# A change to a kernel

A Trainium2 kernel in raw Bass. Each change is traced through the code before it is run; then its result is given, and at the end why.

## The inputs

From the reference program:

~~~python
D_MODEL = 1024
BATCH = 1
SEQ = 256
DEPTH = 2
CHUNK = 64
Q_BLOCK = 128
D_SSM = 512
SSM_GROUP = 16
N_GROUPS = D_SSM // SSM_GROUP
STATE = 64
N_HEADS = 8
HEAD_DIM = 64
D_ATTN = N_HEADS * HEAD_DIM
IDX_HEADS = 8
IDX_DIM = 32
TOPK_MAX = 256
IDX_SCALE = (IDX_HEADS ** -0.5) * (IDX_DIM ** -0.5)
ATTN_SCALE = HEAD_DIM ** -0.5
N_BUCKETS = 32
MAX_DIST = 128
D_FF = 2816
N_BRANCH = 2
IN_SIZES = (D_SSM, D_ATTN, D_ATTN, D_ATTN, IDX_HEADS * IDX_DIM, IDX_DIM, IDX_HEADS, D_MODEL, D_MODEL)
D_IN = sum(IN_SIZES)
ALPHA = (2 * DEPTH) ** 0.25
BETA = (8 * DEPTH) ** -0.25
LN_EPS = 1e-5
kernel_name = "hybrid_s5_dsa_macaron_deepnorm"
_drawn_inputs = setup_inputs
def setup_inputs(seed: int = 0) -> dict:
    key = jax.random.key(seed)
    ks = jax.random.split(key, 24)
    nrm = lambda k, shape, scale: jax.random.normal(k, shape, jnp.float32) * scale
    L_ = DEPTH
    lam_im0 = jnp.pi * jnp.arange(STATE, dtype=jnp.float32)
    return {
        "x": nrm(ks[0], (BATCH, SEQ, D_MODEL), 1.0),
        "ffn1_w_up": nrm(ks[1], (L_, D_MODEL, 2 * D_FF), D_MODEL ** -0.5),
        "ffn1_w_down": nrm(ks[2], (L_, D_FF, D_MODEL), BETA * D_FF ** -0.5),
        "ln1_g": 1.0 + nrm(ks[3], (L_, D_MODEL), 0.02),
        "ln1_b": nrm(ks[4], (L_, D_MODEL), 0.02),
        "w_in": nrm(ks[5], (L_, D_MODEL, D_IN), D_MODEL ** -0.5),
        "ssm_lam_re": -0.5 + nrm(ks[6], (L_, N_GROUPS, STATE), 0.01),
        "ssm_lam_im": lam_im0 + nrm(ks[7], (L_, N_GROUPS, STATE), 0.01),
        "ssm_log_dt": jax.random.uniform(ks[8], (L_, N_GROUPS), jnp.float32,
                                         math.log(1e-3), math.log(1e-1)),
        "ssm_b_re": nrm(ks[9], (L_, N_GROUPS, STATE, SSM_GROUP), (2 * SSM_GROUP) ** -0.5),
        "ssm_b_im": nrm(ks[10], (L_, N_GROUPS, STATE, SSM_GROUP), (2 * SSM_GROUP) ** -0.5),
        "ssm_c_re": nrm(ks[11], (L_, N_GROUPS, SSM_GROUP, STATE), STATE ** -0.5),
        "ssm_c_im": nrm(ks[12], (L_, N_GROUPS, SSM_GROUP, STATE), STATE ** -0.5),
        "ssm_d": nrm(ks[13], (L_, D_SSM), 1.0),
        "ssm_w_glu": nrm(ks[14], (L_, D_SSM, D_SSM), D_SSM ** -0.5),
        "w_branch": nrm(ks[15], (L_, N_BRANCH, D_SSM, D_MODEL), BETA * D_SSM ** -0.5),
        "w_out": nrm(ks[16], (L_, D_MODEL, D_MODEL), BETA * D_MODEL ** -0.5),
        "ln2_g": 1.0 + nrm(ks[17], (L_, D_MODEL), 0.02),
        "ln2_b": nrm(ks[18], (L_, D_MODEL), 0.02),
        "ffn2_w_up": nrm(ks[19], (L_, D_MODEL, 2 * D_FF), D_MODEL ** -0.5),
        "ffn2_w_down": nrm(ks[20], (L_, D_FF, D_MODEL), BETA * D_FF ** -0.5),
        "ln3_g": 1.0 + nrm(ks[21], (L_, D_MODEL), 0.02),
        "ln3_b": nrm(ks[22], (L_, D_MODEL), 0.02),
        "rel_bias": nrm(ks[23], (N_BUCKETS, N_HEADS), 0.5),
    }
def setup_inputs(seed=0):
    import zlib
    import numpy as np
    out = dict(_drawn_inputs(seed))
    spreads = {}
    factors = {'ssm_lam_re': 64.0,
     'ssm_lam_im': 64.0,
     'ssm_log_dt': 64.0,
     'ssm_b_re': 64.0,
     'ssm_b_im': 64.0,
     'ssm_c_re': 64.0,
     'ssm_c_im': 64.0,
     'ssm_w_glu': 3.725,
     'rel_bias': 4.518}
    for name, (base, spread) in spreads.items():
        noise = np.random.default_rng([zlib.crc32(name.encode()), seed]).standard_normal(out[name].shape)
        drawn = base * np.exp(spread * noise) if base else spread * noise
        out[name] = __import__('jax').numpy.asarray(drawn.astype(out[name].dtype))
    for name, factor in factors.items():
        out[name] = (out[name] * factor).astype(out[name].dtype)
    return out
~~~

## The kernel

This version passes the check below. Parts that the changes do not touch are left out, as marked.

~~~python
import math
from contextlib import ExitStack
import concourse.bass as bass
from concourse import mybir
F32 = mybir.dt.float32
F32R = mybir.dt.float32r
BF16 = mybir.dt.bfloat16
ALU = mybir.AluOpType
ACT = mybir.ActivationFunctionType
P = 128
SEQ = 256
D = 1024
DEPTH = 2
D_FF = 2816
# ... lines 15 to 32 left out
NT = SEQ // P
KT = D // P
CW = 256
NC_UP = D_FF // CW
HK = D_FF // P
NJ = N_GROUPS // 2
NQ = D_SSM // P
HALF = SEQ // 2
QW = 1024
RAW = 4
RING = 8
UP_Q = 4 * NC_UP
# ... lines 45 to 51 left out
OUT_Q = KT
MIX_Q = PROJ_Q + 2 * BRANCH_Q + GLU_Q + OUT_Q
MIX0 = FFN_Q
FFN2_0 = MIX0 + MIX_Q
LAYER_Q = FFN2_0 + FFN_Q
GLU0 = MIX0 + PROJ_Q
BRA0 = GLU0 + GLU_Q
BRS0 = BRA0 + BRANCH_Q
# ... lines 60 to 65 stand in the diff
IDX_AT = [(2, 1, 1), (2, 1, 3), (3, 0, 2)]
OUT_AT = [(5, 1, 1), (6, 0, 1), (7, 1, 1), (8, 0, 1)]
ATT_C = 6
SCORES_AT, TRANSPOSE_AT, VALUES_AT = 3, 7, 8
LAST_VALUES_AT = 22
# ... lines 71 to 80 left out
KEYS = [P, SEQ]
# ... lines 82 to 86 left out
def build(nc, A, out):
    sem = nc.alloc_semaphore
    def sb(name, shape, dt=F32):
        return nc.alloc_sbuf_tensor(name, shape, dt)
    raw = sb("raw", [P, RAW, QW])
    ring_at = (nc.sbuf_base + 31) // 32 * 32
# ... lines 93 to 100 stand in the diff
    y_hl = nc.alloc_sbuf_tensor_at("y_hl", [P, 2, NQ, SEQ], F32R, offset=tab_at)
    ys_hl = nc.alloc_sbuf_tensor_at("ys_hl", [P, 2, NQ, SEQ], F32R, offset=tab_at + 4 * NJ * HALF)
    y_h, y_l, ys_h, ys_l = y_hl[:, 0], y_hl[:, 1], ys_hl[:, 0], ys_hl[:, 1]
    b_t = sb("b_t", [P, 4, NQ, P])
    c_t = sb("c_t", [P, 4, NJ, 32])
    k0_t = sb("k0_t", [P, NQ, P])
    ident = sb("ident", [P, P])
    ident_bf = sb("ident_bf", [P, P], BF16)
    cst = sb("cst", [P, 16])
    spare = sb("spare", [P, 4])
    started = sb("started", [P, 3])
    stats = sb("stats", [P, NT, 2, 6])
    end_stats = sb("end_stats", [P, 4, 6])
    mean_var = sb("mean_var", [P, NT, 2])
    var_eps = sb("var_eps", [P, NT, 1])
    rstd = sb("rstd", [P, NT, 1])
    small = sb("small", [P, 24, NJ])
    d_col = sb("d_col", [P, NQ])
    wi = sb("wi", [P, NT, IDX_HEADS])
    max8 = sb("max8", [P, 8])
    neg_max = sb("neg_max", [P, COMBOS])
    row_sum = sb("row_sum", [P, COMBOS])
    inv_sum = sb("inv_sum", [P, COMBOS])
# ... lines 124 to 126 left out
    at = [arena]
    def place(name, shape, dt=F32, size=4):
        t = nc.alloc_sbuf_tensor_at(name, shape, dt, offset=at[0])
# ... lines 130 to 135 left out
    hh = place("hh", [P, HK, SEQ], F32R)
    hl_at = at[0]
    hl = place("hl", [P, HK, SEQ], F32R)
    x_cols = nc.alloc_sbuf_tensor_at("x_cols", [P, NT, 2, 512], F32, offset=hl_at + 4 * SEQ * (HK - KT))
    silu = place("silu", [P, NT, CW])
# ... lines 141 to 147 left out
    at[0] = affine_at
    bias_sb = place("bias_sb", [N_HEADS, 2 * SEQ])
    bias_tab = place("bias_tab", [N_HEADS, N_BUCKETS])
    at[0] = arena
# ... lines 152 to 157 left out
    at[0] = qk_at
    ya_h = place("ya_h", [P, 4, SEQ], F32R)
    ya_l = place("ya_l", [P, 4, SEQ], F32R)
    qi_t = place("qi_t", [P, 2, SEQ])
    ki_t = place("ki_t", [P, SEQ])
    stg_at = at[0]
    bias_g = place("bias_g", [P, 2, 3 * P])
    at[0] = stg_at
    affine_mix = place("affine_mix", [P, 2, D])
    at[0] = stg_at
    stg = place("stg", [P, 2, NT, 512])
    score = place("score", [P, NT, SEQ])
    mask = place("mask", [P, 3 * P], BF16, 2)
    relu_at = at[0]
    relu = place("relu", [P, 5, SEQ])
    at[0] = relu_at
    prob = place("prob", [P, 2, 3 * P])
    prob_t = place("prob_t", [P, 2, 3, P])
    ssm_at = at[0]
# ... lines 177 to 179 left out
    at[0] = ssm_at
    glu = place("glu", [P, NQ, SEQ])
    ps = nc.alloc_psum_tensor("ps", [P, 8, 512], F32)
    bias_rows = nc.dram_tensor("bias_rows", (N_HEADS, 512), F32, kind="Internal").ap()
    raw_landed = [sem(f"raw_landed{i}") for i in range(RAW)]
    xt_landed = [sem(f"xt_landed{i}") for i in range(2 * NT)]
    x_landed = [sem(f"x_landed{i}") for i in range(NT)]
    g_landed = [sem(f"g_landed{i}") for i in range(2)]
    S = {}
# ... lines 189 to 203 stand in the diff
    def tok(i):
        return slice(i * P, (i + 1) * P)
    def f32(ap):
        return ap.bitcast(F32)
    def used(s):
        return START + s
    def first(l):
        return l * LAYER_Q
    def mix(l, s):
        return l * LAYER_Q + s
    def width(s):
        r = s % LAYER_Q
        return 2 * PROJ[(r - MIX0) // 4][2] if MIX0 <= r < GLU0 else QW
# ... lines 217 to 234 stand in the diff
        else:
            eng.wait_ge(S["pe_used"], used(tile(l, c) + 4))
    def wait_acc(eng, n, s_end, t, half):
        if t == 1 and half == 1:
            eng.wait_ge(S["pe_used"], used(s_end))
        else:
            eng.wait_ge(S["acc_done"], 3 * n + 2 * t + half + 1)
    def xt_part(stage, i, half):
        return part(stage, i, half) - 2 * NT
    def x_cols_half(i, half):
        return x_cols[:, i, half, :].rearrange("p (k n) -> p k n", n=P)
    def xt_half(i, half):
        return ps[:, XT[i] + half, :].rearrange("p (k n) -> p k n", n=P)
# ... lines 248 to 256 left out
    with block:
        @block.sync
        def _(sp):
            def load(passed, s, pairs):
                if s >= RAW:
                    sp.wait_ge(S["split_done"], used(s - RAW + 1) + passed)
# ... lines 263 to 266 left out
            def up_chunk(l, i, s, w, c, tiles=range(4)):
                for q in tiles:
                    dst = raw[:, (s + q) % RAW, :].rearrange("p (t g n) -> p t g n", t=2, g=2)
                    load(RING * i, s + q, [(dst[:, :, g], w[l, :, 2 * q:2 * q + 2, g, c, :]) for g in range(2)])
# ... lines 271 to 283 left out
            def ffn(l, which, n, s0):
                w_up = A[f"ffn{which}_w_up"].rearrange("l (t p) (g c n) -> l p t g c n", p=P, g=2, c=NC_UP)
                w_dn = A[f"ffn{which}_w_down"].rearrange("l (k p) (h n) -> l k p h n", p=P, h=2)
                for c in range(PEEL):
                    if n == 0 and c == 0:
# ... lines 289 to 294 left out
                        sp.dma_start(ident[:, :], A["ident"]).then_inc(S["ident_landed"], 16)
# ... lines 296 to 336 left out
            for half in range(2):
                cols = slice(512 * half, 512 * half + 512)
# ... lines 339 to 345 left out
        def _(act):
            def split_hi(i, s):
                w = width(s)
                act.wait_ge(raw_landed[s % RAW], 32 * (2 * i + s // RAW + 1))
                if s >= RING:
                    act.wait_ge(S["pe_used"], used(s - RING + 1) + RING * i)
                nc.scalar.copy(whi[:, s % RING, 0:w], raw[:, s % RAW, 0:w]).then_inc(S["hi_done"], 1)
            def splits(s, n=4):
                for q in range(n):
                    split_hi(0, s + q)
            def x_hi(t, i, halves=range(2)):
                for half in halves:
# ... lines 358 to 379 stand in the diff
            def prepare_b(l, q):
                act.wait_ge(S["bt_done"], NQ * l + q + 1)
                nc.scalar.copy(b_t[:, :, q, :], ps[:, 0, :].rearrange("p (v n) -> p v n", v=4)
                               ).then_inc(S["bt_ready"], 1)
            def transition(stage, s, l=None):
                splits(s, 4)
                x_hi(stage, 0)
                splits(s + 4, 4)
                if l is not None:
# ... lines 389 to 405 stand in the diff
                    prepare_b(prep, NQ - 1)
            def proj_read(l, c, t):
                wait_proj(act, l, c, t)
                name, col, w = PROJ[c]
                src = ps[:, proj_bank(c, t), :]
                ins = None
                if name == "u":
                    ins = nc.scalar.copy(stg[:, c % 2, t, :], src)
                elif name == "idx":
                    nh = IDX_HEADS * IDX_DIM
                    nc.scalar.copy(stg[:, c % 2, t, 0:nh], src[:, 0:nh])
                    nc.scalar.copy(stg[:, c % 2, t, nh:nh + P].rearrange("p (r n) -> p r n", r=4),
                                   src[:, nh:nh + IDX_DIM].unsqueeze(1).to_broadcast([P, 4, IDX_DIM]))
                    ins = nc.scalar.mul(wi[:, t, :], src[:, nh + IDX_DIM:w], IDX_SCALE)
                elif name == "v":
                    ins = nc.scalar.copy(v_sb[:, t, :], src)
# ... lines 422 to 447 left out
            def bu_copy(l, half):
                act.wait_ge(S["bu_done"], 2 * l + half + 1)
                for q in (2 * half, 2 * half + 1):
                    at = (q % 2) * SEQ
                    src = ps[:, BU:BU + 4, at:at + SEQ].rearrange("p r (v n) -> p v r n", v=2)
                    nc.scalar.copy(turned_in(q), src).then_inc(S["bu_read"], 1)
            def relu_read(l, n):
# ... lines 455 to 461 left out
                for hd in heads:
                    at = hd // 4 * P if n == 0 else 0
# ... lines 464 to 506 left out
            def ya_hi(l, p):
                act.wait_ge(S["pv_done"], N_PAIRS * l + p + 1)
                nc.scalar.copy(ya_h[:, p, :], ps[:, PV, 0:SEQ]).then_inc(S["yah_done"], 1)
            def load_table(func):
                nc.scalar.activation(started[:, 2:3], started[:, 0:1], func)
            def mixer(l):
# ... lines 513 to 540 left out
                def gelu(g):
# ... lines 542 to 546 left out
                    nc.scalar.copy(y_h[:, cols, :], u_t[:, cols, :]).then_inc(S["yh_done"], 1)
# ... lines 548 to 574 left out
                for g in range(2):
                    if g == 0:
                        act.wait_ge(S["gm_done"], l + 1)
                    else:
                        act.wait_ge(S["pe_used"], used(mix(l, GLU0 + GLU_Q)))
# ... lines 580 to 588 left out
                def m_hi(t):
                    act.wait_ge(S["mt_done"], NT * l + t + 1)
                    nc.scalar.mul(xh[:, :, tok(t)], merged_view(t), 0.5).then_inc(S["mh_done"], 1)
# ... lines 592 to 603 left out
            nc.scalar.copy(whi[:, 0, 0:512], raw[:, 0, 0:512]).then_inc(S["first_hi"], 1)
            act.wait_ge(raw_landed[0], 32)
            nc.scalar.copy(whi[:, 0, 512:1024], raw[:, 0, 512:1024]).then_inc(S["hi_done"], 1)
# ... lines 607 to 612 left out
            for l in range(DEPTH):
                ffn(2 * l, first(l), 0 if l == 0 else None)
# ... lines 615 to 618 left out
                if following is not None:
                    transition(3 * following, first(following))
        @block.tensor
        def _(pe):
# ... lines 623 to 626 left out
            def w(ring, s, a, b):
                return ring[:, s % RING, a:b]
            def wait_split(s, i=0):
                pe.wait_ge(S["split_done"], used(s + 1) + RING * i)
            def x_transpose(stage, i, halves=range(2)):
                for half in halves:
                    pe.wait_ge(S["tok_ready"], ready(stage, i, half))
                    for k in range(4 * half, 4 * half + 4):
# ... lines 635 to 655 stand in the diff
                        k = 2 * q + kk
                        a, b2 = kk * 512, kk * 512 + 512
                        ins = split_mm(ps[:, 2 * b + t, :], xh[:, k, tok(t)], xl[:, k, tok(t)],
                                       w(whi, s + q, a, b2), w(wlo, s + q, a, b2), k == 0, k == KT - 1)
                    if t == 1:
                        ins.then_inc(S["pe_used"], 1)
                    if q == 1 and between is not None:
# ... lines 663 to 671 stand in the diff
                    return nc.tensor.matmul(ps[:, t, :], a[:, k, tok(t)], w(ring, q, at, at + 512),
                                            start=start, stop=stop)
                pe.wait_ge(S["xh_done"], part(0, 0, 0))
                pe.wait_ge(S["first_hi"], 1)
                product(xh, whi, 0, 0, 0, start=True)
                pe.wait_ge(S["x_ready"], part(0, 0, 0))
                product(xl, whi, 0, 0, 0)
                pe.wait_ge(S["first_lo"], 1)
                product(xh, wlo, 0, 0, 0)
                pe.wait_ge(S["hi_done"], 1)
                product(xh, whi, 0, 1, 0)
                product(xl, whi, 0, 1, 0)
                wait_split(0)
                product(xh, wlo, 0, 1, 0)
                pe.wait_ge(S["xh_done"], part(0, 1, 0))
                for k in range(2):
                    product(xh, whi, 0, k, 1, start=k == 0)
                    product(xh, wlo, 0, k, 1)
                pe.wait_ge(S["x_ready"], part(0, 1, 0))
                for k in range(2):
                    ins = product(xl, whi, 0, k, 1)
                ins.then_inc(S["pe_used"], 1)
                for q in range(1, 4):
                    for t in range(NT):
# ... lines 696 to 698 left out
                        for k in (2 * q, 2 * q + 1):
                            for a in (xh, xl):
                                product(a, whi, q, k, t)
                        if t == 0:
                            wait_split(q)
                        for k in (2 * q, 2 * q + 1):
                            ins = product(xh, wlo, q, k, t, stop=k == KT - 1)
                        if t == 1:
                            ins.then_inc(S["pe_used"], 1)
# ... lines 708 to 722 stand in the diff
                                   w(whi, s, n * 512, n * 512 + 512), w(wlo, s, n * 512, n * 512 + 512),
                                   k == 0, k == last)
                return ins
            def last_tiles(s, k0, n, t, ah, al):
                for half in range(2):
                    cols = slice(half * 512, half * 512 + 512)
                    for k in range(k0, n):
                        if t == 0 and half == 0:
                            wait_split(s + k)
                        ins = split_mm(ps[:, ACC[t] + half, :], ah[:, k, tok(t)], al[:, k, tok(t)],
                                       whi[:, (s + k) % RING, cols], wlo[:, (s + k) % RING, cols], k == 0, k == n - 1)
                        if t == 1 and half == 1:
                            ins.then_inc(S["pe_used"], 1)
                    if t == 0 or half == 0:
                        ins.then_inc(S["acc_done"], 1)
            def late_pass(f, s, k0, n, ah, al, stage, prep):
                for k in range(k0, n - LAST_K):
                    if k % 2 == 0:
                        pe.wait_ge(S["h_split"], steps(f, k // 2) + 1)
                    wait_split(s + k)
                    wide_k(s + k, k, 0, ah, al, ACC[0], n - 1)
                if prep is not None:
                    prepare_quarter(prep, f, NQ - 1)
                pe.wait_ge(S["h_split"], steps(f, NC_UP - 1) + 1)
                last_tiles(s, n - LAST_K, n, 0, ah, al)
                for k in range(k0, n - (END_K if stage is None else LAST_K)):
# ... lines 749 to 754 stand in the diff
                    end_tiles(s, n - END_K, n, ah, al)
            def end_tiles(s, k0, n, ah, al):
                def piece(bank, a, b, tiles, start=False):
                    at = a % 512 if bank else 0
                    for k in tiles:
                        ins = split_mm(ps[:, bank, at:at + b - a], ah[:, k, tok(1)], al[:, k, tok(1)],
                                       whi[:, (s + k) % RING, a:b], wlo[:, (s + k) % RING, a:b],
                                       start and k == tiles[0], k == n - 1)
                        if bank == 0 or b - a == 512 and k >= n - END_K and k < n - LAST_K and a == 512:
                            ins.then_inc(S["pe_used"], 1)
                    return ins
                piece(ACC[1], 0, 512, range(k0, n)).then_inc(S["acc_done"], 1)
                piece(ACC[1] + 1, 512, 1024, range(k0, n - LAST_K))
                piece(ACC[1] + 1, 512, 768, range(n - LAST_K, n)).then_inc(S["rest_done"], 1)
                piece(0, 768, 1024, range(n - LAST_K, n), True)
# ... lines 770 to 776 stand in the diff
                    pe.wait_ge(S["k0_ready"], NQ * l + q)
                for v in range(4):
                    ins = nc.tensor.transpose(ps[:, 0, v * P:v * P + P], b_bar[:, v, :], ident[:, :])
                ins.then_inc(S["bt_done"], 1)
                for r in range(4):
# ... lines 782 to 784 left out
                    ins = nc.tensor.matmul(o, b_bar[:, 1, 32 * r:32 * r + 32], c_t[:, 1, j, :],
                                           start=False, stop=True)
                ins.then_inc(S["k0_done"], 1)
            def ffn(f, stage, s0, following, prep):
                if f == 0:
# ... lines 790 to 803 stand in the diff
                        pe.wait_ge(S["h_split"], steps(f, k // 2) + 1)
                    wait_split(s + k)
# ... lines 806 to 813 stand in the diff
            def proj_transpose(l, c):
                for t in range(NT):
                    pe.wait_ge(S["proj_read"], 2 * NPROJ * l + 2 * c + t + 1)
                    if c > 0:
                        pe.wait_ge(S["pt_read"], 4 * l + 2 * (c - 1) + t + 1)
                    for k in range(3 if c == 1 else 4):
                        ins = nc.tensor.transpose(ps[:, PT + t, k * P:k * P + P],
                                                  stg[:, c % 2, t, k * P:k * P + P], ident[:, :])
                    ins.then_inc(S["pt_done"], 1)
            def ssm_in(l, half):
                if half == 0:
                    pe.wait_ge(S["pt_read"], 4 * l + 2)
                    pe.wait_ge(S["bt_ready"], NQ * (l + 1))
# ... lines 827 to 829 left out
                for q in (2 * half, 2 * half + 1):
                    u = u_t[:, q, :].rearrange("p (c e) -> p c e", e=2)
                    for v in range(2):
                        at = (q % 2) * SEQ + v * HALF
                        for e in range(2):
                            for r in range(4):
                                rows = slice(32 * r, 32 * r + 32)
                                ins = nc.tensor.matmul(ps[:, BU + r, at:at + HALF],
# ... lines 838 to 840 left out
            def ssm_out(l, q):
                pe.wait_ge(S["states_ready"], NQ * l + q + 1)
                if q == 0:
                    pe.wait_ge(S["proj_read"], 2 * NPROJ * l + 8)
                    pe.wait_ge(S["k0_ready"], NQ * (l + 1))
# ... lines 846 to 857 left out
            def idx_scores(l, n):
# ... lines 859 to 864 left out
                for hd in heads:
                    rows = slice(32 * (hd % 4), 32 * (hd % 4) + 32)
                    at = hd // 4 * P if n == 0 else 0
# ... lines 868 to 933 left out
            def gate_product(l):
                pe.wait_ge(S["y_split"], 2 * l + 2)
                wait_split(mix(l, GLU0 + GLU_Q - 1))
                for m in range(4):
                    for k in range(4):
# ... lines 939 to 942 left out
                        if m == 3 and k % 2 == 1:
                            ins.then_inc(S["pe_used"], 1)
                        elif m == 1 and k == 3:
                            ins.then_inc(S["gm_done"], 1)
            def turned_projection(l, c):
# ... lines 948 to 951 left out
                for k in range(KT):
# ... lines 953 to 966 left out
                    if k % 2 == 1:
                        ins.then_inc(S["pe_used"], 1)
                    hooks(l, c, k // 4, k % 4)
            def mixer(l):
                stage = 3 * l + 1
                order = [(0, 0), (1, 0), (0, 1), (1, 1)] + [(c, t) for c in range(2, NPROJ) for t in range(NT)]
                for c, t in order:
# ... lines 974 to 980 left out
                    for q in range(4):
# ... lines 982 to 984 left out
                        if c == 0 and q % 2 == 0:
                            pe.wait_ge(S["x_ready"], part(stage, t, q // 2))
# ... lines 987 to 991 left out
                        if t == 1:
                            ins.then_inc(S["pe_used"], 1)
# ... lines 994 to 1000 left out
                for t in range(NT):
                    if t == 1:
                        pe.wait_ge(S["proj_read"], 2 * NPROJ * (l + 1))
                    for k in range(BRANCH_Q):
                        wait_split(mix(l, BRA0 + k))
                        ins = wide_k(mix(l, BRA0 + k), k, t, ya_h, ya_l, 4 - 4 * t, BRANCH_Q - 1)
                        if t == 1:
                            ins.then_inc(S["pe_used"], 1)
# ... lines 1009 to 1011 left out
                for t in range(NT):
                    for k in range(BRANCH_Q):
                        wait_split(mix(l, BRS0 + k))
                        ins = wide_k(mix(l, BRS0 + k), k, t, ys_h, ys_l, 2 + 4 * t, BRANCH_Q - 1)
                        if t == 1:
                            ins.then_inc(S["pe_used"], 1)
# ... lines 1018 to 1029 left out
                for k in range(OUT_Q - LAST_K):
                    ins = wide_k(mix(l, OUT0 + k), k, 1, xh, xl, ACC[1], OUT_Q - 1)
                    ins.then_inc(S["pe_used"], 1)
                x_transpose(3 * l + 2, 0)
                last_tiles(mix(l, OUT0), OUT_Q - LAST_K, OUT_Q, 1, xh, xl)
            def merged_transpose(l, t):
                pe.wait_ge(S["merged_ready"], NT * l + t + 1)
                for k in range(KT):
                    bank = 4 - 4 * t + k // 4
# ... lines 1039 to 1046 left out
            for l in range(DEPTH):
                ffn(2 * l, 3 * l, first(l), 3 * l + 1, 0 if l == 0 else None)
# ... lines 1049 to 1054 left out
        def _(dve):
            chain = [0]
            def link(ins):
                ins.then_inc(S["dve_chain"], 1)
                chain[0] += 1
                dve.wait_ge(S["dve_chain"], chain[0])
# ... lines 1061 to 1063 left out
            def split_lo(i, s):
                w = width(s)
                dve.wait_ge(S["hi_done"], s + 1 + RING * i)
                nc.vector.tensor_tensor(wlo[:, s % RING, 0:w], raw[:, s % RAW, 0:w],
                                        f32(whi[:, s % RING, 0:w]), ALU.subtract
                                        ).then_inc(S["split_done"], 1)
            def splits(s, n=4):
                for q in range(n):
                    split_lo(0, s + q)
            def x_lo(stage, i, halves=range(2)):
                for half in halves:
                    k = slice(4 * half, 4 * half + 4)
# ... lines 1076 to 1099 stand in the diff
                for j in range(2):
                    cols = slice(512 * j, 512 * j + 512)
                    wait_acc(dve, n, s_end, i, j)
                    link(nc.vector.scalar_tensor_tensor(out=x[:, i, cols], in0=x[:, i, cols], scalar=ALPHA,
                                                        in1=ps[:, ACC[i] + j, :], op0=ALU.mult, op1=ALU.add))
                    link(nc.vector.bn_stats(stats[:, i, j, :], x[:, i, cols]))
                hold()
                link(nc.vector.bn_aggr(mean_var[:, i, :], stats[:, i, :, :].rearrange("p a b -> p (a b)")))
# ... lines 1108 to 1110 left out
                link(nc.vector.scalar_tensor_tensor(out=x[:, i, :], in0=x[:, i, :],
                                                    scalar=mean_var[:, i, 0:1], in1=aff[:, 0, :],
                                                    op0=ALU.subtract, op1=ALU.mult))
                if between is not None:
                    between()
                dve.wait_ge(S["rstd_ready"], 2 * n + i + 1)
                for j in range(2):
                    cols = slice(512 * j, 512 * j + 512)
                    nc.vector.scalar_tensor_tensor(out=x[:, i, cols], in0=x[:, i, cols], scalar=rstd[:, i, 0:1],
                                                   in1=aff[:, 1, cols], op0=ALU.mult, op1=ALU.add
                                                   ).then_inc(S["tok_ready"], 1)
            def end_norm(n, s_end, aff):
                def residual(a, b, bank):
                    at = a % 512
                    link(nc.vector.scalar_tensor_tensor(out=x[:, 1, a:b], in0=x[:, 1, a:b], scalar=ALPHA,
                                                        in1=ps[:, bank, at:at + b - a], op0=ALU.mult, op1=ALU.add))
                def moments(j):
                    link(nc.vector.bn_stats(end_stats[:, j, :], x[:, 1, 256 * j:256 * j + 256]))
# ... lines 1129 to 1135 left out
                dve.wait_ge(S["pe_used"], used(s_end))
# ... lines 1137 to 1142 left out
                link(nc.vector.scalar_tensor_tensor(out=x[:, 1, :], in0=x[:, 1, :], scalar=mean_var[:, 1, 0:1],
                                                    in1=aff[:, 0, :], op0=ALU.subtract, op1=ALU.mult))
                dve.wait_ge(S["rstd_ready"], 2 * n + 2)
                for a, b in END_PIECES:
                    nc.vector.scalar_tensor_tensor(out=x[:, 1, a:b], in0=x[:, 1, a:b], scalar=rstd[:, 1, 0:1],
                                                   in1=aff[:, 1, a:b], op0=ALU.mult, op1=ALU.add
# ... lines 1149 to 1157 left out
            def clamp(l):
                dve.wait_ge(S["par_landed"], 16 * (l + 1))
                nc.vector.tensor_scalar(small[:, 0, :], params[:, 0, :], LAM_MAX, None, ALU.min
                                        ).then_inc(S["lam_ready"], 1)
            def negate_c(l):
                dve.wait_ge(S["c_landed"], 16 * (l + 1))
                nc.vector.tensor_scalar(c_t[:, 1, :, :], c_t[:, 1, :, :], -1.0, None, ALU.mult
                                        ).then_inc(S["ct_ready"], 1)
            def prepare_k0(l, q):
                dve.wait_ge(S["k0_done"], NQ * l + q + 1)
                for r in range(4):
                    rows = slice(32 * r, 32 * r + 32)
# ... lines 1170 to 1186 stand in the diff
                        prepare_k0(prep, PREP[k])
                if prep is not None:
                    prepare_k0(prep, NQ - 1)
            def ssm_turn(l, q, first=None, second=None):
                dve.wait_ge(S["bu_read"], NQ * l + q + 1)
# ... lines 1192 to 1196 left out
                link(nc.vector.tensor_tensor(t, g[:, ::-1], si, ALU.mult))
                if first is not None:
                    first()
                link(nc.vector.tensor_tensor(g, g, co, ALU.mult))
                if second is not None:
                    second()
                nc.vector.tensor_tensor(g[:, 0], g[:, 0], t[:, 0], ALU.add)
                link(nc.vector.tensor_tensor(g[:, 1], g[:, 1], t[:, 1], ALU.subtract))
            def ssm_scan(l, q):
                dve.wait_ge(S["decay_ready"], NQ * l + q + 1)
                g = turned_in(q)
                for v in range(2):
                    flat = g[:, v].rearrange("p r n -> p (r n)")
                    ins = nc.vector.tensor_tensor_scan(out=flat, data0=decay[:, q % 2].rearrange("p r n -> p (r n)"),
                                                       data1=flat, initial=0.0, op0=ALU.mult, op1=ALU.add)
                ins.then_inc(S["scan_done"], 1)
            def idx_add(l, n):
# ... lines 1214 to 1224 left out
                nc.vector.tensor_tensor(out, a, b, ALU.add).then_inc(S["idx_added"], 1)
# ... lines 1226 to 1260 left out
            def mixer(l):
# ... lines 1262 to 1277 left out
                def gate_merge(t):
                    if t == 0:
                        dve.wait_ge(S["bra_done"], l + 1)
                    else:
                        dve.wait_ge(S["pe_used"], used(mix(l, BRA0 + BRANCH_Q)))
                    ga = gates[:, t, 1, :].rearrange("p (b n) -> p b n", b=2)
                    nc.vector.scalar_tensor_tensor(out=ga, in0=ga, scalar=1.0, in1=ps[:, 4 - 4 * t:6 - 4 * t, :],
                                                   op0=ALU.add, op1=ALU.mult).then_inc(S["bra_read"], 1)
                for j in range(SLOTS):
# ... lines 1287 to 1316 left out
                    if j == 18:
                        dve.wait_ge(S["y_used"], NQ * (l + 1))
                        dve.wait_ge(S["d_landed"], 16 * (l + 1))
# ... lines 1320 to 1356 left out
                def merge(t):
                    if t == 0:
                        dve.wait_ge(S["brs_done"], l + 1)
                    else:
                        dve.wait_ge(S["pe_used"], used(mix(l, BRS0 + BRANCH_Q)))
# ... lines 1362 to 1380 left out
            nc.vector.memset(started[:, 1:2], 0.0).then_inc(S["pe_used"], START)
# ... lines 1382 to 1402 left out
            nc.vector.tensor_copy(ident_bf[:, :], ident[:, :]).then_inc(S["const_ready"], 1)
# ... lines 1404 to 1416 left out
        def _(pool):
            chain = [0]
            def link(ins):
                ins.then_inc(S["pool_chain"], 1)
                chain[0] += 1
                pool.wait_ge(S["pool_chain"], chain[0])
# ... lines 1423 to 1454 left out
            def prepare(l):
                if l == 0:
                    pool.wait_ge(S["split_done"], used(1))
# ... lines 1458 to 1460 left out
                pool.dma_start(params[:, :, :], A["ssm_params"][l]).then_inc(S["par_landed"], 16)
                pool.dma_start(d_col[:, :], A["ssm_d_cols"][l]).then_inc(S["d_landed"], 16)
                if l == 0:
                    gather_bias()
                pool.wait_ge(S["par_landed"], 16 * (l + 1))
                pool.wait_ge(S["lam_ready"], l + 1)
# ... lines 1467 to 1509 left out
                pool.dma_start(b_raw[:, :, :, :], A["ssm_b_rows"][l]).then_inc(S["b_landed"], 16)
                pool.dma_start(c_t[:, 0:2, :, :], A["ssm_c_rows"][l]).then_inc(S["c_landed"], 16)
                n = 1
                while n < HALF:
                    step = min(NJ, 4 * P // n)
                    for j in range(0, NJ, step):
# ... lines 1516 to 1520 left out
                        c0, s0 = tab_c[:, js, 0:n], tab_s[:, js, 0:n]
# ... lines 1522 to 1533 left out
                pool.wait_ge(S["b_landed"], 16 * (l + 1))
# ... lines 1535 to 1587 left out
            def states(l):
# ... lines 1589 to 1593 left out
                pool.wait_ge(S["split_done"], used(mix(l, MIX0 + RING + 16)))
# ... lines 1595 to 1660 left out
~~~

## The check

Each version is built for the chip and then run in the instruction-level simulator with its race detector on. The run must end, and the outputs must be finite and agree with the reference within bounds. A version can fail by a data race, a semaphore race, a deadlock, NaN or inf, wrong values, a read of memory that it has not written, or a refusal by the build. The simulator fills memory that was never written with NaN and refuses most reads of bytes that still belong to an earlier tile.

## Change 1, to the kernel above

~~~diff
--- before.py
+++ after.py
@@ -60,6 +60,7 @@
 OUT0 = BRS0 + BRANCH_Q
 PEEL = 3
 LOOP_I = (NC_UP - PEEL) // 2
+OLD_C = 2
 PAIR_IN = [(2, 0, 0), (2, 0, 3)]
 TURN_AT = [(1, 1, 1), (2, 0, 1)]
 TURNED = {2: 0, 3: 6}
@@ -93,8 +94,8 @@
     whi = sb("whi", [P, RING, QW], F32R)
     wlo = sb("wlo", [P, RING, QW], F32R)
     x = sb("x", [P, NT, D])
-    xh = sb("xh", [P, KT, SEQ], F32R)
-    xl = sb("xl", [P, KT, SEQ], F32R)
+    x_hl = sb("x_hl", [P, 2, KT, SEQ], F32R)
+    xh, xl = x_hl[:, 0], x_hl[:, 1]
     tab_at = (nc.sbuf_base + 31) // 32 * 32
     tab_c = sb("tab_c", [P, NJ, HALF])
     tab_s = sb("tab_s", [P, NJ, HALF])
@@ -189,15 +190,16 @@
     for name in ("first_landed first_hi first_lo hi_done split_done pe_used rest_done ident_landed const_landed affine_landed const_ready tok_ready "
                  "xt_done xh_done x_ready up_done silu_done h_ready ht_done hh_done h_split acc_done "
                  "var_ready rstd_ready dve_chain pool_chain out_done bias_built bias_stored "
-                 "par_landed b_landed c_landed d_landed lam_ready "
+                 "gate_sum gate_silu up_h par_landed b_landed c_landed d_landed lam_ready "
                  "angle_ready sincos_ready bbar_ready bt_done bt_ready ct_ready k0_done k0_ready ca_ready "
                  "proj_done proj_read pt_done pt_read bu_done bu_read decay_ready scan_done states_ready y_used "
                  "idx_done relu_done weighted idx_added mask_ready mask_set s_done neg_max_ready exp_done prt_done prt_read "
                  "pv_done inv_ready prob_ready yah_done ya_split bra_read y_sum gelu_done yh_done y_split gm_done "
                  "tanh_done glu_ready ysh_done ys_split brs_done bra_done merged_ready mt_done mh_done m_split").split():
         S[name] = sem(name)
-    ACC = [2, 6]
-    XT = [4, 6]
+    ACC = [2, 4]
+    XT = [0, 6]
+    UP_BANKS = [(0, 6), (2, 4)]
     BU, PV, TB, YB = 2, 3, 5, 6
     TP = [5, 3]
     PT = 6
@@ -217,18 +219,22 @@
     def tile(l, c):
         return mix(l, MIX0 + 4 * c)
     def proj_bank(c, t):
-        return (4 if c == 1 else 0) + t
+        return (2 if c == 1 else 0) + t
     def ready(stage, i=NT - 1, half=1):
         return 2 * (NT * (stage - 1) + i) + half + 1
     def part(stage, i, half):
         return 2 * NT * stage + (NT * half + i if stage == 0 else 2 * i + half) + 1
     def steps(f, c):
         return f * NC_UP + c
-    def wait_up(eng, i, f, s, c, t):
+    def by_tokens(f, c):
+        return OLD_C * f + c
+    def by_features(f, c):
+        return (NC_UP - OLD_C) * f + c - OLD_C
+    def wait_up(eng, f, s, c, t):
         if t == 0:
-            eng.wait_ge(S["up_done"], steps(f, c) + 1)
+            eng.wait_ge(S["up_done"], by_tokens(f, c) + 1)
         else:
-            eng.wait_ge(S["pe_used"], used(s + 4) + RING * i)
+            eng.wait_ge(S["pe_used"], used(s + 4))
     def wait_proj(eng, l, c, t):
         if t == 0:
             eng.wait_ge(S["proj_done"], l * NPROJ + c + 1)
@@ -358,22 +364,31 @@
                     act.wait_ge(S["xt_done"], xt_part(t, i, half))
                     nc.scalar.copy(xh[:, 4 * half:4 * half + 4, tok(i)], xt_half(i, half)
                                    ).then_inc(S["xh_done"], 1)
-            def h_hi(f, c, b):
-                act.wait_ge(S["ht_done"], steps(f, c) + 1)
-                nc.scalar.copy(hh[:, bass.ds(2 * c, 2), :],
-                               ps[:, 4 + b, :].rearrange("p (k n) -> p k n", k=2)).then_inc(S["hh_done"], 1)
-            def up_chunk(i, f, s, c, b, first=False):
+            def h_hi(f, c):
+                act.wait_ge(S["ht_done"], by_tokens(f, c) + 1)
+                nc.scalar.copy(hh[:, 2 * c:2 * c + 2, :],
+                               ps[:, 4 + c, :].rearrange("p (k n) -> p k n", k=2)).then_inc(S["hh_done"], 1)
+            def token_chunk(f, s, c):
                 for t in range(NT):
-                    wait_up(act, i, f, s, c, t)
-                    if not first:
-                        act.wait_ge(S["h_ready"], 2 * steps(f, c) + t - 1)
-                    nc.scalar.activation(silu[:, t, :], ps[:, 2 * b + t, 0:CW], ACT.Silu
+                    wait_up(act, f, s, c, t)
+                    if c > 0:
+                        act.wait_ge(S["h_ready"], 2 * by_tokens(f, c) + t - 1)
+                    nc.scalar.activation(silu[:, t, :], ps[:, 2 * c + t, 0:CW], ACT.Silu
                                          ).then_inc(S["silu_done"], 1)
                     if t == 0:
                         for q in range(4):
-                            split_hi(i, s + RING + q)
-                if not first:
-                    h_hi(f, c - 1, 1 - b)
+                            split_hi(0, s + RING + q)
+                if c > 0:
+                    h_hi(f, c - 1)
+            def feature_chunk(i, f, s, c):
+                split_hi(i, s + RING)
+                split_hi(i, s + RING + 1)
+                act.wait_ge(S["gate_sum"], by_features(f, c) + 1)
+                nc.scalar.activation(silu[:, :, :], silu[:, :, :], ACT.Silu).then_inc(S["gate_silu"], 1)
+                split_hi(i, s + RING + 2)
+                act.wait_ge(S["up_h"], by_features(f, c) + 1)
+                nc.scalar.copy(hh[:, bass.ds(2 * c, 2), :], h[:, 0, :, :]).then_inc(S["hh_done"], 1)
+                split_hi(i, s + RING + 3)
             def prepare_angles(l):
                 act.wait_ge(S["angle_ready"], l + 1)
                 nc.scalar.activation(small[:, 6:8, :], small[:, 4:6, :], ACT.Sin).then_inc(S["sincos_ready"], 1)
@@ -389,17 +404,18 @@
                     proj_read(l, 0, 0)
                 x_hi(stage, 1)
             def ffn(f, s0, prep):
-                for c in range(PEEL):
-                    up_chunk(0, f, s0 + 4 * c, c, c % 2, first=c == 0)
+                for c in range(OLD_C):
+                    token_chunk(f, s0 + 4 * c, c)
                     if c == 1 and prep is not None:
                         prepare_angles(prep)
+                h_hi(f, OLD_C - 1)
+                for c in range(OLD_C, PEEL):
+                    feature_chunk(0, f, s0 + 4 * c, c)
                 with act.Fori(0, LOOP_I) as i:
                     for e in range(2):
-                        up_chunk(i, f, s0 + 4 * (PEEL + e), 2 * i + PEEL + e, (PEEL + e) % 2)
+                        feature_chunk(i, f, s0 + 4 * (PEEL + e), 2 * i + PEEL + e)
                 for k in range(HK - RING):
                     splits(s0 + UP_Q + RING + k, 1)
-                    if k == 5:
-                        h_hi(f, NC_UP - 1, (NC_UP - 1) % 2)
                     if prep is not None and k in PREP:
                         prepare_b(prep, PREP[k])
                 if prep is not None:
@@ -635,21 +651,17 @@
                         ins = nc.tensor.transpose(ps[:, XT[i] + half, (k % 4) * P:(k % 4 + 1) * P],
                                                   x[:, i, k * P:(k + 1) * P], ident[:, :])
                     ins.then_inc(S["xt_done"], 1)
-            def h_transpose(f, c, b, reused=True):
-                if reused:
-                    pe.wait_ge(S["h_split"], steps(f, c) - 1)
-                pe.wait_ge(S["h_ready"], 2 * steps(f, c) + 2)
+            def h_transpose(f, c):
+                pe.wait_ge(S["h_ready"], 2 * by_tokens(f, c) + 2)
                 for k in range(2):
                     for i in range(NT):
-                        ins = nc.tensor.transpose(ps[:, 4 + b, k * SEQ + i * P:k * SEQ + (i + 1) * P],
-                                                  h[:, b, i, k * P:(k + 1) * P], ident[:, :])
+                        ins = nc.tensor.transpose(ps[:, 4 + c, k * SEQ + i * P:k * SEQ + (i + 1) * P],
+                                                  h[:, c, i, k * P:(k + 1) * P], ident[:, :])
                 ins.then_inc(S["ht_done"], 1)
-            def up_pass(i, f, s, c, b, t, wait_bank=True, between=None, stage=None):
-                if wait_bank:
-                    pe.wait_ge(S["h_ready"], 2 * steps(f, c - 2) + t + 1)
+            def up_pass(s, b, t, between=None, stage=None):
                 for q in range(4):
                     if t == 0:
-                        wait_split(s + q, i)
+                        wait_split(s + q)
                     if stage is not None and q % 2 == 0:
                         pe.wait_ge(S["x_ready"], part(stage, t, q // 2))
                     for kk in range(2):
@@ -663,9 +675,25 @@
                         between()
                 if t == 0:
                     ins.then_inc(S["up_done"], 1)
-            def up_chunk(i, f, s, c, b):
-                for t in range(NT):
-                    up_pass(i, f, s, c, b, t)
+            def feature_chunk(i, f, s, c, b, first=False):
+                if first:
+                    pe.wait_ge(S["h_ready"], 2 * by_tokens(f, 0) + NT)
+                else:
+                    pe.wait_ge(S["h_split"], steps(f, c - 2) + 1)
+                for q in range(4):
+                    wait_split(s + q, i)
+                    for kk in range(2):
+                        k = 2 * q + kk
+                        for g in range(2):
+                            for m in range(2):
+                                bank, at = UP_BANKS[b][g] + m, kk * 512 + g * CW + m * P
+                                nc.tensor.matmul(ps[:, bank, :], w(whi, s + q, at, at + P), x_hl[:, :, k, :],
+                                                 start=k == 0, stop=False)
+                                ins = nc.tensor.matmul(ps[:, bank, 0:SEQ], w(wlo, s + q, at, at + P), xh[:, k, :],
+                                                       start=False, stop=k == KT - 1)
+                    ins.then_inc(S["pe_used"], 1)
+                    if q == 1 and first:
+                        h_transpose(f, OLD_C - 1)
             def opening():
                 def product(a, ring, q, k, t, start=False, stop=False):
                     at = k % 2 * 512
@@ -708,15 +736,15 @@
                         elif q == 3:
                             ins.then_inc(S["up_done"], 1)
                 pe.wait_ge(S["ident_landed"], 16)
-                up_pass(0, 0, 4, 1, 1, 0, False)
-                up_pass(0, 0, 4, 1, 1, 1, False)
-                h_transpose(0, 0, 0, False)
+                up_pass(4, 1, 0)
+                up_pass(4, 1, 1)
+                h_transpose(0, 0)
             def first_chunks(f, s, stage):
-                up_pass(0, f, s, 0, 0, 0, False, None, stage)
-                up_pass(0, f, s + 4, 1, 1, 0, False, lambda: x_transpose(stage, 1))
-                up_pass(0, f, s, 0, 0, 1, False, None, stage)
-                up_pass(0, f, s + 4, 1, 1, 1, False)
-                h_transpose(f, 0, 0, False)
+                up_pass(s, 0, 0, None, stage)
+                up_pass(s + 4, 1, 0, lambda: x_transpose(stage, 1))
+                up_pass(s, 0, 1, None, stage)
+                up_pass(s + 4, 1, 1)
+                h_transpose(f, 0)
             def wide_k(s, k, t, ah, al, bank, last):
                 for n in range(2):
                     ins = split_mm(ps[:, bank + n, :], ah[:, k, tok(t)], al[:, k, tok(t)],
@@ -749,6 +777,9 @@
                     ins = wide_k(s + k, k, 1, ah, al, ACC[1], n - 1)
                     ins.then_inc(S["pe_used"], 1)
                 if stage is not None:
+                    if prep is not None:
+                        pe.wait_ge(S["bt_ready"], NQ * (prep + 1))
+                        pe.wait_ge(S["k0_ready"], NQ * (prep + 1))
                     x_transpose(stage, 0)
                     last_tiles(s, n - LAST_K, n, 1, ah, al)
                 else:
@@ -770,7 +801,7 @@
             def prepare_quarter(l, f, q):
                 pe.wait_ge(S["bbar_ready"], NQ * l + q + 1)
                 if q == 0:
-                    pe.wait_ge(S["h_ready"], 2 * steps(f, NC_UP - 1) + NT)
+                    pe.wait_ge(S["h_split"], steps(f, NC_UP - 1) + 1)
                     pe.wait_ge(S["ct_ready"], l + 1)
                 else:
                     pe.wait_ge(S["bt_ready"], NQ * l + q)
@@ -790,14 +821,11 @@
                     opening()
                 else:
                     first_chunks(f, s0, stage)
-                for c in range(2, PEEL):
-                    up_chunk(0, f, s0 + 4 * c, c, c % 2)
-                    h_transpose(f, c - 1, (c - 1) % 2, False)
+                for c in range(OLD_C, PEEL):
+                    feature_chunk(0, f, s0 + 4 * c, c, c % 2, c == OLD_C)
                 with pe.Fori(0, LOOP_I) as i:
                     for e in range(2):
-                        c = 2 * i + PEEL + e
-                        up_chunk(i, f, s0 + 4 * (PEEL + e), c, (PEEL + e) % 2)
-                        h_transpose(f, c - 1, (PEEL + e - 1) % 2)
+                        feature_chunk(i, f, s0 + 4 * (PEEL + e), 2 * i + PEEL + e, (PEEL + e) % 2)
                 s = s0 + UP_Q
                 for k in range(HK - RING):
                     if k % 2 == 0:
@@ -806,8 +834,6 @@
                     for t in range(NT):
                         ins = wide_k(s + k, k, t, hh, hl, ACC[t], HK - 1)
                     ins.then_inc(S["pe_used"], 1)
-                    if k == 5:
-                        h_transpose(f, NC_UP - 1, (NC_UP - 1) % 2)
                     if prep is not None and k in PREP:
                         prepare_quarter(prep, f, PREP[k])
                 late_pass(f, s, HK - RING, HK, hh, hl, following, prep)
@@ -1076,24 +1102,40 @@
                     dve.wait_ge(S["xh_done"], part(stage, i, half))
                     nc.vector.tensor_tensor(xl[:, k, tok(i)], xt_half(i, half), f32(xh[:, k, tok(i)]), ALU.subtract
                                             ).then_inc(S["x_ready"], 1)
-            def h_lo(f, c, b):
+            def h_lo(f, c):
                 dve.wait_ge(S["hh_done"], steps(f, c) + 1)
-                k = bass.ds(2 * c, 2)
-                nc.vector.tensor_tensor(hl[:, k, :], ps[:, 4 + b, :].rearrange("p (k n) -> p k n", k=2),
+                k = slice(2 * c, 2 * c + 2)
+                nc.vector.tensor_tensor(hl[:, k, :], ps[:, 4 + c, :].rearrange("p (k n) -> p k n", k=2),
                                         f32(hh[:, k, :]), ALU.subtract).then_inc(S["h_split"], 1)
-            def up_chunk(i, f, s, c, b, first=False, early=False):
+            def token_chunk(f, s, c):
                 for t in range(NT):
-                    dve.wait_ge(S["silu_done"], 2 * steps(f, c) + t + 1)
-                    if not early:
-                        dve.wait_ge(S["ht_done"], steps(f, c) - 1)
-                    nc.vector.scalar_tensor_tensor(out=h[:, b, t, :], in0=silu[:, t, :], scalar=0.5,
-                                                   in1=ps[:, 2 * b + t, CW:2 * CW], op0=ALU.mult,
+                    dve.wait_ge(S["silu_done"], 2 * by_tokens(f, c) + t + 1)
+                    nc.vector.scalar_tensor_tensor(out=h[:, c, t, :], in0=silu[:, t, :], scalar=0.5,
+                                                   in1=ps[:, 2 * c + t, CW:2 * CW], op0=ALU.mult,
                                                    op1=ALU.mult).then_inc(S["h_ready"], 1)
                     if t == 0:
                         for q in range(4):
-                            split_lo(i, s + RING + q)
-                if not first:
-                    h_lo(f, c - 1, 1 - b)
+                            split_lo(0, s + RING + q)
+                if c > 0:
+                    h_lo(f, c - 1)
+            def feature_chunk(i, f, s, c, b):
+                def halves(g):
+                    banks = slice(UP_BANKS[b][g], UP_BANKS[b][g] + 2)
+                    return ps[:, banks, 0:SEQ], ps[:, banks, SEQ:2 * SEQ]
+                split_lo(i, s + RING)
+                split_lo(i, s + RING + 1)
+                dve.wait_ge(S["pe_used"], used(s + 4) + RING * i)
+                nc.vector.tensor_tensor(silu[:, :, :], *halves(0), ALU.add).then_inc(S["gate_sum"], 1)
+                link(nc.vector.tensor_tensor(h[:, 0, :, :], *halves(1), ALU.add))
+                split_lo(i, s + RING + 2)
+                dve.wait_ge(S["gate_silu"], by_features(f, c) + 1)
+                nc.vector.scalar_tensor_tensor(out=h[:, 0, :, :], in0=silu[:, :, :], scalar=0.5, in1=h[:, 0, :, :],
+                                               op0=ALU.mult, op1=ALU.mult).then_inc(S["up_h"], 1)
+                split_lo(i, s + RING + 3)
+                dve.wait_ge(S["hh_done"], steps(f, c) + 1)
+                k = bass.ds(2 * c, 2)
+                nc.vector.tensor_tensor(hl[:, k, :], h[:, 0, :, :], f32(hh[:, k, :]), ALU.subtract
+                                        ).then_inc(S["h_split"], 1)
             def norm(n, s_end, i, aff, between=None):
                 if n == 0:
                     dve.wait_ge(x_landed[i], 16)
@@ -1170,17 +1212,18 @@
                     ins = nc.vector.tensor_copy(k0_t[rows, q, rows], ps[rows, 1, 256:288])
                 ins.then_inc(S["k0_ready"], 1)
             def ffn(f, s0, prep):
-                for c in range(PEEL):
-                    up_chunk(0, f, s0 + 4 * c, c, c % 2, first=c == 0, early=c < 2)
+                for c in range(OLD_C):
+                    token_chunk(f, s0 + 4 * c, c)
                     if c == 0 and prep is not None:
                         clamp(prep)
+                h_lo(f, OLD_C - 1)
+                for c in range(OLD_C, PEEL):
+                    feature_chunk(0, f, s0 + 4 * c, c, c % 2)
                 with dve.Fori(0, LOOP_I) as i:
                     for e in range(2):
-                        up_chunk(i, f, s0 + 4 * (PEEL + e), 2 * i + PEEL + e, (PEEL + e) % 2)
+                        feature_chunk(i, f, s0 + 4 * (PEEL + e), 2 * i + PEEL + e, (PEEL + e) % 2)
                 for k in range(HK - RING):
                     splits(s0 + UP_Q + RING + k, 1)
-                    if k == 5:
-                        h_lo(f, NC_UP - 1, (NC_UP - 1) % 2)
                     if k == 0 and prep is not None:
                         negate_c(prep)
                     if prep is not None and k in PREP:
~~~

### Trace

1. Hunks in order.
 - `OLD_C = 2` added.
 - `xh`, `xl` become views of one `x_hl [P, 2, KT, SEQ]`, same bytes in total.
 - Semaphores `gate_sum gate_silu up_h` added; `ACC` [2,6] to [2,4]; `XT` [4,6] to [0,6]; `UP_BANKS = [(0, 6), (2, 4)]`.
 - `proj_bank` for c = 1 moves from 4,5 to 2,3.
 - `by_tokens`, `by_features` added, `wait_up` loses `i`.
 - ACT: `token_chunk` for chunks 0,1, `feature_chunk` for 2..10; the late `h_hi` at k == 5 goes.
 - PE: `h_transpose` only for chunks 0,1 (banks 4,5); `feature_chunk` writes four banks; `up_pass` loses its bank wait; waits on `bt_ready`/`k0_ready` before `x_transpose`; `prepare_quarter` waits on `h_split`; the k == 5 `h_transpose` goes.
 - DVE: `token_chunk`, `feature_chunk` (two sums, product, low part); the late `h_lo` goes.

2. Token chunk counts. PE raises `up_done` once per chunk 0,1, so `by_tokens(f, c) + 1` is 1, 2 for f = 0 and 3, 4 for f = 1. `silu_done` and `h_ready` rise twice per chunk: 4 per ffn, matching `2 * by_tokens + t + 1`. `h_split` and `hh_done` get 2 from token chunks and 9 from feature chunks, 11 = NC_UP per ffn, so `steps` still fits. `by_features` runs 0..8, 9 per ffn. The counts agree.

3. Can the change-over deadlock at chunk 2? PE waits `h_ready` ≥ 2, then `wait_split(8)`; slots 8..11 are split by ACT and DVE in token chunk 0, behind `pe_used` 1..4, which PE raised earlier. At q == 1 PE runs `h_transpose(f, 1)`, waiting for `h_ready` 4 from DVE's token chunk 1. That chunk's splits 12..15 need `pe_used` 5..8, also raised earlier. ACT `h_hi(1)` then has `ht_done` 2, and DVE `h_lo(1)` follows. Chunk 3 waits `h_split` ≥ 2, which comes. No cycle.

4. Feature chunk handshake. DVE waits `used(s + 4) + RING * i`, sums into `silu`, raises `gate_sum`; ACT applies Silu in place, raises `gate_silu`; DVE multiplies, raises `up_h`; ACT copies to `hh`, raises `hh_done`; DVE subtracts. `h[:, 0]` from the second sum is read again after `link`, which waits for its completion. The next chunk's overwrite of `h[:, 0]` follows the wait on `hh_done`, so ACT's read has ended. At chunk 2, the overwrite follows `pe_used` 12, behind PE's transpose of `h[:, 0]`. ACT's and PE's reads of `h[:, 0]` are ordered before these overwrites. ACT's splits interleave as slot 0,1, silu, 2, copy, 3, with DVE taking the same order. No cycle.

5. Shapes. `x_hl[:, :, k, :]` is 2 × 256 = 512 moving columns, one bank. `at = kk * 512 + g * CW + m * P` gives feature m·128+p of gate or up. `h[:, 0, :, :]` is [P, 2, 256], reused as (m, token) since NT = 2 and CW = SEQ; it lands at `hh` rows 2c, 2c+1. The `wlo` product accumulates only in columns 0:SEQ, where the `xh·whi` part lies; columns SEQ:512 hold `xl·whi`. Stopping the second half with `stop=False` changes no data: the Trainium skill's PSUM page says `last_mm` has no observable effect.

6. Operands of the sums: `tensor_tensor(silu[:, :, :], *halves(0), ALU.add)` takes both tensor inputs from PSUM. The Trainium skill's PSUM page says VectorE takes at most one tensor input from PSUM, and that a second one is read as zeros with no error. On the chip this drops the `xl·whi` half. Is it a build refusal? The page states that no error is reported and names no build check, so a refusal is possible but not shown. Whether the simulator zeroes the operand is not shown either. A standing fault, of uncertain visibility.

7. Banks inside the up phase. Chunk 2 (b = 0) takes 0,1 (free by `h_ready` 2) and 6,7; for later ffns, 6,7 held XT[1], drained by the `x_ready` waits of `up_pass(s, 0, 1, None, stage)`. Chunk 3 (b = 1) takes 2..5; `h_split` ≥ 2 follows `h_lo(1)`, hence the reads of banks 2,3 by token chunk 1 and of 4,5 by both `h_hi`/`h_lo`. Chunk 4 takes 0,1,6,7 after `h_split` for chunk 2. Middle trips follow c − 2. These close.

8. XT[0] = 0: `x_transpose(stage, 0)` fills banks 0 and 1. `up_pass(s, 0, 0, None, stage)` overwrites bank 0 after `x_ready` for half 0, which read bank 0; the t = 1 pass takes bank 1 after half 1 was awaited. Before the transpose with `prep`, the new waits on `bt_ready` and `k0_ready` cover the reads of banks 0 and 1. These close.

9. Leaving the up phase. The last chunks are c = 9 (i = 3, e = 0, b = 1: banks 2..5) and c = 10 (b = 0: banks 0,1,6,7). Down products then write `ACC` = 2,3 and 4,5, exactly chunk 9's banks. What makes PE wait for DVE's reads of chunk 9?
 - Chunk 10's entry: `pe.wait_ge(S["h_split"], steps(f, c - 2) + 1)` is chunk 8 only.
 - Chunk 10's `wait_split(s + q, i)`: slots 40..43. DVE splits slots 4c + 8 + q in chunk c, so these come from chunk 8.
 - Down k = 0: `h_split` ≥ `steps(f, 0) + 1`, long met, then `wait_split(s + k)` for slot 44.

10. Slot 44 belongs to DVE's chunk 9: 4·9 + 8 = 44. In `feature_chunk` the order is `split_lo(i, s + RING)`, `split_lo(i, s + RING + 1)`, then the `pe_used` wait, then the two PSUM sums. So split 44 and 45 are raised before the reads of banks 2,3 (gate) and 4,5 (up). DVE can raise 44 and 45 while chunk 9 is still in PE (split_hi needs only `pe_used` 37, 38). Thus k = 0 and k = 1 may be issued with nothing ordering them behind chunk 9's sums. Only k = 2, waiting for slot 46, is behind both sums: the second is linked before `split_lo(i, s + RING + 2)`.

11. Could another edge do it? PE's queue orders chunk 10 before k = 0, but chunk 10 takes no token from DVE's chunk 9. In the old code `h_transpose(f, 9)` within chunk 10 waited for `h_ready` of chunk 9, which followed the read of banks 2,3; its removal took that wait away. Besides the `h_split` wait of step 9, nothing else stands before the products of k = 0 and k = 1 in the k loop: `wait_split`, then `for t in range(NT): ins = wide_k(...)`. With `k == 0` as start, `wide_k` overwrites banks 2..5. In practice chunk 10's matmuls usually give DVE time, but no semaphore says so. This occurs in every ffn, first in f = 0.

12. Chunk 10's own banks: `prepare_quarter` for q == 0 waits `h_split` for chunk 10 before writing banks 0 and 1. The late passes wait `steps(f, NC_UP - 1) + 1`. These close. The mixer's other bank uses are partly left out and are not judged.

13. Ranking. The missing order between DVE's sums over banks 2..5 in chunk 9 and PE's k = 0 down products is present in every schedule as an unordered pair, and in the first ffn. The two-PSUM operand could be refused at build or give wrong values, but the first is unsupported by any stated check, and wrong outputs would be seen after the race. The forecast is a PSUM data race.

Verdict before the run: it fails with a data race (chance of passing: 12 in 100).

### Result

The version was refused by the build.

~~~text
AssertionError: tensor_tensor: in0 and in1 cannot both be in PSUM; an instruction reads at most one non-scalar input from PSUM (copy one to SBUF first)
  line 1080, in build: @block.vector
  line 1449, in _: ffn(2 * l, first(l), 0 if l == 0 else None)
  line 1221, in ffn: feature_chunk(0, f, s0 + 4 * c, c, c % 2)
  line 1128, in feature_chunk: nc.vector.tensor_tensor(silu[:, :, :], *halves(0), ALU.add).then_inc(S["gate_sum"], 1)
~~~

## Trying a fix

Step 6 found the operand fault: `halves(0)` and `halves(1)` are both PSUM views, so line 1128 is refused, as the second sum would be. One half must reach SBUF first, ordered by a loop-aware count: `link`'s `chain[0]` freezes inside `dve.Fori`. Steps 9 to 11's missing wait is supplied too.

~~~diff
--- before.py
+++ after.py
@@ -191,5 +191,5 @@
                  "xt_done xh_done x_ready up_done silu_done h_ready ht_done hh_done h_split acc_done "
                  "var_ready rstd_ready dve_chain pool_chain out_done bias_built bias_stored "
-                 "gate_sum gate_silu up_h par_landed b_landed c_landed d_landed lam_ready "
+                 "low_copied gate_sum gate_silu up_h par_landed b_landed c_landed d_landed lam_ready "
                  "angle_ready sincos_ready bbar_ready bt_done bt_ready ct_ready k0_done k0_ready ca_ready "
                  "proj_done proj_read pt_done pt_read bu_done bu_read decay_ready scan_done states_ready y_used "
@@ -828,4 +828,5 @@
                         feature_chunk(i, f, s0 + 4 * (PEEL + e), 2 * i + PEEL + e, (PEEL + e) % 2)
                 s = s0 + UP_Q
+                pe.wait_ge(S["h_split"], steps(f, NC_UP - 2) + 1)
                 for k in range(HK - RING):
                     if k % 2 == 0:
@@ -1126,6 +1127,12 @@
                 split_lo(i, s + RING + 1)
                 dve.wait_ge(S["pe_used"], used(s + 4) + RING * i)
-                nc.vector.tensor_tensor(silu[:, :, :], *halves(0), ALU.add).then_inc(S["gate_sum"], 1)
-                link(nc.vector.tensor_tensor(h[:, 0, :, :], *halves(1), ALU.add))
+                dve.wait_ge(S["h_split"], steps(f, c))
+                gate_hi, gate_lo = halves(0)
+                up_hi, up_lo = halves(1)
+                nc.vector.tensor_copy(silu[:, :, :], gate_lo)
+                nc.vector.tensor_copy(h[:, 0, :, :], up_lo).then_inc(S["low_copied"], 1)
+                dve.wait_ge(S["low_copied"], by_features(f, c) + 1)
+                nc.vector.tensor_tensor(h[:, 0, :, :], up_hi, h[:, 0, :, :], ALU.add)
+                nc.vector.tensor_tensor(silu[:, :, :], gate_hi, silu[:, :, :], ALU.add).then_inc(S["gate_sum"], 1)
                 split_lo(i, s + RING + 2)
                 dve.wait_ge(S["gate_silu"], by_features(f, c) + 1)
~~~

Each sum now reads one PSUM and one SBUF operand. `low_copied` counts 9 per ffn, in step with `by_features`; `gate_sum` comes after both sums, so `gate_silu` also covers `h[:, 0]`. The wait for chunk 9's `h_split` frees banks 2 to 5 and needs only slots that chunk 9 itself splits. The risks are the reliance on VectorE's in-order completion for the unsignalled copy and sum, and the mixer's left-out uses of the moved banks. Passing is more likely than not. Chance of passing: 66 in 100.

The patched version passed the check.

The pass confirms the cured refusal; the `low_copied` order and the tensor-engine wait were not tested alone, and nothing was run on a chip. The same holds for `dve.wait_ge(S["h_split"], steps(f, c))`, which the forecast does not name: it holds each chunk's copies behind the previous chunk's subtraction, which reads `h[:, 0]`. The tensor engine's wait for `h_split` asks for more than the banks need: given in-order completion, `gate_sum` already stands behind all four reads of them. In the forecast, "needs only slots that chunk 9 itself splits" is false: its products also need slots 36 to 39, split in chunk 7.

## Why change 1 failed

The deciding rule is the one that step 6 cites from the PSUM page of the Trainium skill: a VectorE instruction may take at most one tensor input from PSUM. The builder enforces it.

Before the change, `scalar_tensor_tensor` kept to it: `in0=silu[:, t, :]` lay in SBUF and only `in1=ps[:, 2 * b + t, CW:2 * CW]` came from PSUM. Splitting each product over two column halves made both addends PSUM slices.

On a chip. The build refuses this version, so no program exists and nothing reaches a chip.

The trace in hindsight. Step 6 reached the very line and cited the right limit, but left a refusal as possible and not shown. Step 13 ranked it below the race, although a build refusal comes before any simulated race.

Step 4 is also wrong in closing the `link` of the second sum. `link` waits for a Python count fixed when the body is built, yet the body runs `LOOP_I` = 4 times under `dve.Fori`. Its two links raise `dve_chain` 8 times while the count grows by 2, so from the second trip the wait can be met early (not run). The patched version drops this `link`: `gate_sum` is raised after both sums, and the wait for `gate_silu` then stands behind them, given the in-order completion on which the forecast relies. Step 10 leans on the same `link` where it puts `k = 2` behind both sums: chunk 9 runs in the last trip, so that wait orders nothing there.

The race of steps 9 to 11 follows from the printed lines but was not run. The patched version closes it with `pe.wait_ge(S["h_split"], steps(f, NC_UP - 2) + 1)`.

To carry over. When a change adds or alters a VectorE instruction with two tensor inputs, trace both to their memory, through helpers and starred arguments too; pointer scalars do not count. Two tensor inputs from PSUM break a stated limit, and for this `tensor_tensor` the builder refuses them before any ordering question arises.
